# A change to a kernel

A Trainium2 kernel in raw Bass. Each change is traced through the code before it is run; then its result is given, and at the end why.

## The inputs

From the reference program:

~~~python
D_MODEL = 1024
BATCH = 1
SEQ = 256
DEPTH = 2
CHUNK = 64
Q_BLOCK = 128
P_DIM = 256
MLA_HEADS = 8
MLA_NOPE = 64
MLA_ROPE = 32
MLA_V = 64
Q_LORA = 256
KV_LORA = 256
ROPE_BASE = 10000.0
SB_HEADS = 8
SB_DIM = 64
FOX_HEADS = 16
FOX_DIM = 64
D_FF = ((-(-8 * D_MODEL // 3)) + 255) // 256 * 256
DEEPNORM_ALPHA = (2.0 * DEPTH) ** 0.25
DEEPNORM_BETA = (8.0 * DEPTH) ** -0.25
N_EVEN = (DEPTH + 1) // 2
N_ODD = DEPTH // 2
IN_A = Q_LORA + KV_LORA + MLA_ROPE
IN_B = 3 * SB_HEADS * SB_DIM
IN_C = 3 * FOX_HEADS * FOX_DIM + FOX_HEADS
MIX_A = MLA_HEADS * MLA_V + SB_HEADS * SB_DIM
MIX_C = FOX_HEADS * FOX_DIM
DEPTH_2 = 1
D_MIX = D_MODEL
RET_HEADS = 4
RET_DK = 128
RET_DV = 128
RET_CHUNK = 128
NSA_HEADS = 8
NSA_KV_GROUPS = 2
NSA_HPG = NSA_HEADS // NSA_KV_GROUPS
NSA_DH = 64
CMP_LEN = 32
CMP_STRIDE = 16
CMP_HID = 256
SEL_BLOCK = 64
SEL_TOPN = 16
WINDOW = 512
FORCED_SCORE = 1e9
ROPE_THETA = 10000.0
PEER_HEADS = 8
PEER_NKEYS = 128
PEER_TOPK = 16
PEER_DQ = 256
def setup_inputs(seed=0):
    out = dict(first_inputs(seed))
    for name, value in second_inputs(seed + 1).items():
        if name != "x":
            out[name + "_2"] = value
    return out
def setup_inputs(seed=0):
    import zlib
    import numpy as np
    out = dict(_drawn_inputs(seed))
    spreads = {}
    factors = {'a_q_norm': 8.0,
     'a_kv_norm': 8.0,
     'ple_b_gate': 8.0,
     'b_ada_2': 3.448,
     'g_norm_mix_2': 8.0,
     'pe_cmp_k_2': 8.0,
     'pe_cmp_v_2': 8.0,
     'w_cmp_k1_2': 3.569,
     'b_cmp_k1_2': 8.0,
     'w_cmp_k2_2': 3.546,
     'b_cmp_v1_2': 40.966,
     'g_norm_ffn_2': 7.647,
     'g_norm_final_2': 7.789}
    for name, (base, spread) in spreads.items():
        noise = np.random.default_rng([zlib.crc32(name.encode()), seed]).standard_normal(out[name].shape)
        drawn = base * np.exp(spread * noise) if base else spread * noise
        out[name] = __import__('jax').numpy.asarray(drawn.astype(out[name].dtype))
    for name, factor in factors.items():
        out[name] = (out[name] * factor).astype(out[name].dtype)
    return out
~~~

## The kernel

This version passes the check below. Parts that the changes do not touch are left out, as marked.

~~~python
from contextlib import ExitStack
import numpy as np
import concourse.bass as bass
from concourse import mybir
F32 = mybir.dt.float32
F32R = mybir.dt.float32r
U32 = mybir.dt.uint32
ALU = mybir.AluOpType
ACT = mybir.ActivationFunctionType
AX = mybir.AxisListType
ENG = mybir.EngineType
P = 128
S = 256
NT = S // P
D = 1024
KD = D // P
HALF = 512
# ... lines 18 to 20 left out
NH = 8
DH = 64
# ... lines 23 to 27 left out
NCB = (S - 32) // 16 + 1
CMPH = 256
NE = 128
PH = 8
TOPK = 16
FIRST = 36
TB = 4
ROUTES = S // TB
LEAD = FIRST + ROUTES
RING = 3
AHEAD = 3
BODY = 2 * RING
PIECE = 1024
# ... lines 41 to 43 left out
EARLY = {}
# ... lines 45 to 61 left out
class Lane:
    def __init__(self, nc, engine, name):
        self.e, self.sem, self.n, self.seen = engine, nc.alloc_semaphore(f"{name}_done"), 0, {}
    def did(self, instruction):
        instruction.then_inc(self.sem, 1)
        self.n += 1
        return (self.sem, self.n)
    def wait(self, *results):
        for r in results:
            if r is None:
                continue
            sem, value = r
            if self.seen.get(id(sem), 0) < value:
                self.e.wait_ge(sem, value)
                self.seen[id(sem)] = value
def build(nc, a, out):
    sp = nc.sync
    pe, act = Lane(nc, nc.tensor, "pe"), Lane(nc, nc.scalar, "act")
    dve, pool = Lane(nc, nc.vector, "dve"), Lane(nc, nc.gpsimd, "pool")
    T, C, V, G = pe.e, act.e, dve.e, pool.e
    lanes = (pe, act, dve, pool)
    base = ExitStack()
    def barrier(who=lanes):
        for lane in who:
            lane.wait(*[(o.sem, o.n) for o in lanes if o.n], used_to_now())
# ... lines 87 to 90 left out
    def load(engine, dst, src, name):
        sem = nc.alloc_semaphore(f"ld_{name}")
        engine.dma_start(dst, src).then_inc(sem, 16)
        return (sem, 16)
    banks = base.enter_context(nc.psum_tensor("bank", [P, 8 * HALF], F32))
    bank = [banks[:, i * HALF:(i + 1) * HALF] for i in range(8)]
    keep = sb(base, "keep", [P, KEEP["_size"]])
    vec = sb(base, "vec", [P, VEC["_size"]])
    x = sb(base, "x", [P, NT, D])
    xs = sb(base, "xs", [P, KD, 2, S], F32R)
    xh, xl = xs[:, :, 0, :], xs[:, :, 1, :]
    ring = [sb(base, f"ring{i}", [P, PIECE]) for i in range(RING)]
    wh = [sb(base, f"wh{i}", [P, PIECE], F32R) for i in range(AHEAD)]
    wl = [sb(base, f"wl{i}", [P, PIECE], F32R) for i in range(AHEAD)]
    mod = sb(base, "mod", [P, 6 * KD])
    gains = sb(base, "gains", [P, 2 * KD])
    nhalf = sb(base, "nhalf", [P, 4])
    ident = keep[:, slice(*KEEP["ident"])]
    iota = keep[:, slice(*KEEP["iota"])]
    ones = keep[:, slice(*KEEP["ones"])]
# ... lines 111 to 113 left out
    pieces = stream.shape[0]
    landed = [nc.alloc_semaphore(f"piece_landed{i}") for i in range(RING)]
    s_high = nc.alloc_semaphore("piece_high")
    s_low = nc.alloc_semaphore("piece_low")
    s_used = nc.alloc_semaphore("piece_used")
    def load_piece(slot, q):
        src = stream[bass.ds(q, 1)].rearrange("a p n -> (a p) n")
        sp.dma_start(ring[slot][:, :], src).then_inc(landed[slot], 16)
    pos = {"q": 0}
    def used_to_now():
        return (s_used, pos["q"]) if pos["q"] else None
    def split_high(q, i=None):
        s, rounds = (0, 0) if i is None else (i * BODY, i * (BODY // RING))
        slot = q % RING
        C.wait_ge(landed[slot], rounds * 16 + 16 * (q // RING + 1))
        if q >= AHEAD:
            C.wait_ge(s_used, s + (q - AHEAD + 1))
        C.activation(wh[q % AHEAD][:, :], ring[slot][:, :], ACT.Copy).then_inc(s_high, 1)
    def split_low(q, i=None, low=V):
        s = 0 if i is None else i * BODY
        slot = q % RING
        low.wait_ge(s_high, s + (q + 1))
        low.tensor_tensor(wl[q % AHEAD][:, :], ring[slot][:, :], wh[q % AHEAD][:, :],
                          ALU.subtract).then_inc(s_low, 1)
# ... lines 138 to 145 stand in the diff
        q = pos["q"]
        piece_ops(q, 0, products)
        pos["q"] = q + 1
        if hold and held["from"] is None:
            held["from"] = q
        if held["from"] is None:
            split_high(q + AHEAD)
        if meantime:
            meantime((s_used, q + 1))
        if held["from"] is None:
            split_low(q + AHEAD, low=low)
            ada_step()
        return (s_used, q + 1)
    def held_pieces():
        return range(held["from"], pos["q"])
# ... lines 161 to 166 left out
            ada_step()
    def mm3(o, left, right, start, stop):
        T.matmul(o, left[0], right[0], start=start, stop=False, skip_group_check=True)
        T.matmul(o, left[0], right[1], start=False, stop=False, skip_group_check=True)
        return T.matmul(o, left[1], right[0], start=False, stop=stop, skip_group_check=True)
    operand = {"ready": [], "first": None}
    def need_x(k):
        if k == 0 and operand["first"]:
            pe.wait(operand["first"])
        elif operand["ready"]:
            pe.wait(operand["ready"][k // 2])
    first_token = {}
    def two_k(dst, j, nk, left, need, hold=False, by_token=False, meantime=None):
        def products(h, l):
            ks = (2 * j, 2 * j + 1)
# ... lines 182 to 187 stand in the diff
                    first_token["done"] = pe.did(last)
            return last
        return step(products, hold=hold, meantime=meantime)
    def no_need(k):
        pass
    def project(left, nk, dst, width=HALF, need=no_need, hold=False, by_token=False):
        if width == HALF:
            for j in range(nk // 2):
                done = two_k(dst, j, nk, left, need_x if left[0] is xh else need, hold and 2 * j + 2 == nk,
                             by_token and 2 * j + 2 == nk)
            return done
        def products(h, l):
            for k in range(nk):
                for t in range(NT):
                    ts = slice(t * P, (t + 1) * P)
                    last = mm3(dst[t], (left[0][:, k, ts], left[1][:, k, ts]),
# ... lines 204 to 206 left out
    def feature_piece(dst, low=V):
        def products(h, l):
            for k in range(KD):
                need_x(k)
                last = mm3(dst, (h[:, k * P:(k + 1) * P], l[:, k * P:(k + 1) * P]),
                           (xh[:, k, :], xl[:, k, :]), k == 0, k == KD - 1)
            return last
        return step(products, low)
# ... lines 215 to 219 left out
    def ada_now():
# ... lines 221 to 223 left out
        if n < 6 * KD:
            act.wait(ada["done"][n - 2] if n >= 2 else None)
            C.dma_start(ada["tile"][n % 2][:, :], a["w_ada"][n]).then_inc(ada["sem"][n % 2], 16)
        if n >= 1:
# ... lines 228 to 230 left out
            ada["done"].append(dve.did(V.tensor_tensor_reduce(
                out=t[:, :], in0=t[:, :], in1=ada["silu_c"][:, :], scale=1.0, scalar=0.0,
                op0=ALU.mult, op1=ALU.add, accum_out=mod[:, m:m + 1])))
# ... lines 234 to 237 left out
    def turn_halves(src, dst_banks, first, second):
        out = []
        for t, normed in ((0, first), (1, second)):
            for k in range(KD):
# ... lines 242 to 244 left out
                if t == 1 and k % 2:
                    out.append(pe.did(last))
        return out
    def split_banks(banks, turned, gain, bias, tmp, lows):
        operand["ready"] = []
        highs = []
        for j in range(len(banks) + 1):
            if j == 0:
# ... lines 253 to 255 left out
                g1 = act.did(C.activation(tmp[:, 1, :], banks[0][:, S:2 * S], ACT.Identity, bias=bias(1), scale=gain(1)))
# ... lines 257 to 259 left out
                operand["first"] = dve.did(V.tensor_tensor(xl[:, 0, :], tmp[:, 0, :], xh[:, 0, :], ALU.subtract))
                C.wait_ge(*g1)
                highs.append((act.did(C.activation(xh[:, 1, :], tmp[:, 1, :], ACT.Copy)), None))
            elif j < len(banks):
# ... lines 264 to 267 left out
                g = act.did(C.activation(tmp[:, k + 1, :], banks[j][:, S:2 * S], ACT.Identity, bias=bias(k + 1),
                                         scale=gain(k + 1)))
                act.wait(g)
                src = tmp[:, k:k + 2, :]
                highs.append((act.did(C.activation(xh[:, 2 * j:2 * j + 2, :], src, ACT.Copy)), src))
            if j > 0:
# ... lines 274 to 276 left out
                if i == 0:
                    lo = dve.did(V.tensor_tensor(xl[:, 1, :], tmp[:, 1, :], xh[:, 1, :], ALU.subtract))
                else:
                    lo = dve.did(V.tensor_tensor(xl[:, 2 * i:2 * i + 2, :], src, xh[:, 2 * i:2 * i + 2, :], ALU.subtract))
                operand["ready"].append(lo)
                if i in lows:
                    q = held["from"] + lows.index(i)
                    split_low(q + AHEAD)
                    if q + 1 < pos["q"]:
                        split_high(q + 1 + AHEAD)
        held_over()
    def rsqrt(dst, src, eps_added):
        pool.wait(eps_added)
        return pool.did(G.tensor_tensor(dst, src, nhalf[:, 0:src.shape[1]], ALU.pow))
# ... lines 291 to 296 left out
        gs = slice(g * HALF, (g + 1) * HALF)
# ... lines 298 to 307 left out
    def layer_norm(z, st, first, y, src, turn_banks, g, b, lows, meanwhile=None):
        r0 = token_scale(st, 0, residual_half(z, st, 1, 0, first, src[0]))
# ... lines 310 to 313 left out
        V.wait_ge(*r0)
# ... lines 315 to 317 left out
        for gs in (slice(0, HALF), slice(HALF, D)):
            n0.append(act.did(C.activation(z[:, 0, gs], z[:, 0, gs], ACT.Identity, bias=ln_nbias[:, 0:1],
                                           scale=ln_rstd[:, 0:1])))
        r1 = token_scale(st, 1, s1)
        V.wait_ge(*r1)
        n1 = []
        for gs in (slice(0, HALF), slice(HALF, D)):
# ... lines 325 to 332 left out
    def rms_begin(ss, n, squared):
        sv0, src = rms["sv0"], ss[:, :, 0]
        V.wait_ge(*squared)
# ... lines 336 to 339 left out
        rms["first"] = dve.did(V.tensor_scalar(sv0[:, :], src, 1.0 / D, 1e-6, ALU.mult, ALU.add))
        rms["powers"] = {}
    def rms_token(ss, n, t, squared):
        V.wait_ge(*rms["first"])
        V.wait_ge(*squared)
        e = dve.did(V.scalar_tensor_tensor(rms["sv"][:, t:t + 1], ss[:, t, n:n + 1], 1.0 / D, rms["sv0"][:, t:t + 1],
                                           ALU.mult, ALU.add))
# ... lines 347 to 349 left out
        gs = slice(g * HALF, (g + 1) * HALF)
# ... lines 351 to 374 left out
    def apart(v, ts, lo=0, n=None):
# ... lines 376 to 381 left out
    def values_T(o, w, v, first=True, last=True):
# ... lines 383 to 387 left out
    def deliver(j, b, done):
        src = b[:, :].rearrange("p (a t) -> p a t", a=2)
        act.wait(done)
# ... lines 391 to 394 left out
    def softmax_stream(units, mask, scale, scores, turns, outs, taken, give, masked, fill, opened=None, closing=None,
# ... lines 396 to 419 left out
        for st in range(len(units) + 3):
            u = st
            if u < len(units):
# ... lines 423 to 429 left out
                masked[u] = dve.did(V.scalar_tensor_tensor(sc[u % 2][:, :], b[:, 0:384], scale, mask,
# ... lines 431 to 435 left out
                C.activation(pr[u % 3][:, 0:P], sc[u % 2][:, 0:P], ACT.Exp, bias=nm[:, u, 0:1],
                             accum_out=sums[:, u, 0:1])
                expd[u] = act.did(C.activation(pr[u % 3][:, P:384], sc[u % 2][:, P:384], ACT.Exp,
                                               bias=nm[:, u, 1:2], accum_out=sums[:, u, 1:2]))
# ... lines 440 to 442 left out
            if 0 <= u < len(units):
# ... lines 444 to 448 left out
                lane = dve if u % 2 else act
                lane.wait(turned[u], valued.get(u - 2))
# ... lines 451 to 459 left out
            if 0 <= u < len(units):
                h, _, _, v, _, first, last_of_head, _ = units[u]
                b = outs[h // 4 % len(outs)]
                T.wait_ge(*moved[u])
                if h % 4 == 0 and first:
# ... lines 465 to 467 left out
                valued[u] = pe.did(values_T(head_region(b, h), pt[u % 2], v, h % 2 == 0 and first and not opened,
# ... lines 469 to 473 left out
    def pair_turn(dst, src, ready, banks, scale=1.0, lane=None):
        done = {}
        for j in range(len(src) // 2):
            b = banks[j % len(banks)]
            pe.wait(*ready, done.get(j - len(banks)))
            for kk in range(2):
                for t in range(NT):
                    s = src[2 * j + kk](t)
                    last = T.transpose(b[0:s.shape[1], kk * S + t * P:kk * S + (t + 1) * P], s, ident)
# ... lines 483 to 485 left out
            if lane is dve:
                V.wait_ge(*tr)
                done[j] = dve.did(V.tensor_copy(dst[0:rows, 2 * j:2 * j + 2, :], src_))
            else:
                C.wait_ge(*tr)
                done[j] = act.did(C.activation(dst[0:rows, 2 * j:2 * j + 2, :], src_, ACT.Copy, scale=scale))
        return done[len(src) // 2 - 1]
    early = ExitStack()
    con = sb(early, "con", [P, EARLY["_size"]])
    def cst(nm_, lo=0, n=None):
        b0, e0 = EARLY[nm_]
        return con[:, b0 + lo:(e0 if n is None else b0 + lo + n)]
    layers = ExitStack()
    rows = sb(layers, "rows", [P, 5, D])
    ada["tile"] = [sb(layers, f"ada{i}", [P, D]) for i in range(2)]
    ada["sem"] = [nc.alloc_semaphore(f"ada_landed{i}") for i in range(2)]
    ada["silu_c"] = sb(layers, "silu_c", [P, D])
    ada["done"] = []
    xt_f = sb(layers, "x_feature_major", [P, KD, S])
    z = sb(layers, "z", [P, NT, D])
    ln_mv = sb(layers, "ln_mv", [P, NT, 2])
    ln_var = sb(layers, "ln_var", [P, NT])
    ln_rstd = sb(layers, "ln_rstd", [P, NT])
# ... lines 509 to 519 stand in the diff
            load_piece(u, RING * i + u)
    for q in range(pieces - pieces % RING, pieces):
        sp.wait_ge(s_low, q - RING + 1)
        load_piece(q % RING, q)
    zero_set = dve.did(V.memset(z[:, 0, 0:S], 0.0))
    half_set = dve.did(V.memset(nhalf[:, :], -0.5))
    T.wait_ge(*zero_set)
    for _ in range(11):
        idle = T.matmul(bank[7][:, 0:S], z[:, 0, 0:P], z[:, 0, 0:S], start=True, stop=True, skip_group_check=True)
    idled = pe.did(idle)
    for j in range(KD // 2):
        js = slice(2 * j, 2 * j + 2)
        act.wait(ld_xt[j])
        hi = act.did(C.activation(xh[:, js, :], xt_f[:, js, :], ACT.Copy))
# ... lines 534 to 540 stand in the diff
        G.wait_ge(s_used, used)
        return load(G, dst, src, nm_)
    def load_tables(used, first, after):
        lo, hi = EARLY[first][0], EARLY[after][0] if after else EARLY["_size"]
        return load_behind(used, con[:, lo:hi], a["early"][:, lo:hi], f"tables_{first}")
    ld_rope = load_tables(1, "cos_a", "chunked")
    later = {}
    def mixer_a():
        scope = ExitStack()
        sbv = xt_f[:, :, :].rearrange("p (t k) s -> p t (k s)", t=NT)
        va = z
        qT = sb(scope, "qa_T", [P, NH, S])
        kT = sb(scope, "ka_T", [P, NH, S])
        sqT = sb(scope, "sbq_T", [P, NH, S])
        skT = sb(scope, "sbk_T", [P, NH // 2, S])
        lz = sb(scope, "sb_l", [P, NH, 384])
# ... lines 557 to 561 left out
        cn = sb(scope, "c_n", [P, NT, HALF])
        ss = sb(scope, "c_ss", [P, 2 * NT])
        sv = sb(scope, "c_sv", [P, 2 * NT])
# ... lines 565 to 570 left out
        rt = [sb(scope, f"rope_a{i}", [P, HALF]) for i in range(2)]
# ... lines 572 to 577 left out
        def sb_piece(kind, m, b, free):
# ... lines 579 to 583 left out
            else:
                act.wait(sq_zero)
                for odd in range(2):
                    rs = slice(odd * DH, (odd + 1) * DH)
                    moved[kind, m] = act.did(C.activation(sqT[rs, 2 * m + odd, :], bank[b][rs, 0:S], ACT.Copy, scale=DH ** -0.5))
# ... lines 589 to 592 left out
        def sb_first(h, b, free):
# ... lines 594 to 598 left out
            ex[h] = act.did(C.activation(lz[:, h, :], az[h % 2][:, :], ACT.Exp, scale=-1.0))
        y = project((xh, xl), KD, bank[0:2])
        for lane in lanes:
            lane.wait(ld_keep, ld_rope, ld_vec, half_set)
        C.wait_ge(*y)
        for t in range(NT):
            for c in range(2):
                sq = act.did(C.activation(cn[:, t, c * 256:(c + 1) * 256], bank[t][:, c * 256:(c + 1) * 256],
                                          ACT.Square, accum_out=ss[:, 2 * t + c:2 * t + c + 1]))
        V.wait_ge(*sq)
        e = dve.did(V.tensor_scalar(sv[:, :], ss[:, :], 1.0 / 256, 1e-6, ALU.mult, ALU.add))
        r = rsqrt(sr[:, :], sv[:, :], e)
# ... lines 611 to 613 left out
        for t in range(NT):
            normed.append(dve.did(V.tensor_tensor(
# ... lines 616 to 624 left out
        for j in range(2):
            for kk in range(2):
                for t in range(NT):
                    k = 2 * j + kk
                    last = T.transpose(bank[3 + j][:, kk * S + t * P:kk * S + (t + 1) * P], cn[:, t, k * P:(k + 1) * P], ident)
            turned.append(pe.did(last))
# ... lines 631 to 637 left out
        c_in = dve.did(V.tensor_tensor(cl[:, :, :], cT, ch[:, :, :], ALU.subtract))
# ... lines 639 to 682 left out
        q2 = pair_turn(qT[:, 4:8, :], [lambda t, h=h: qa[:, t, h, :] for h in range(4, 8)], [q1], [bank[7], bank[0]])
# ... lines 684 to 702 left out
        for lane in (pe, dve):
            lane.wait(later["masks"])
# ... lines 705 to 713 left out
        def sb_softplus(h):
            V.wait_ge(*scored[h])
            dve.wait(ln)
            s1 = dve.did(V.scalar_tensor_tensor(lz[:, h, :], zb[h % 2][:, 0:384], 0.0, lz[:, h, :], ALU.max, ALU.add))
# ... lines 718 to 759 left out
    def mixer_c(st, norm):
# ... lines 761 to 778 left out
        def give(j, b, done):
            src = b[:, :].rearrange("p (a t) -> p a t", a=2)
            C.wait_ge(*done)
# ... lines 782 to 784 left out
        def v_piece(c, half, b):
            def products(h, l):
                for kk in range(4):
                    k = 4 * half + kk
                    need_x(k)
                    for t in range(NT):
                        ts = slice(t * P, (t + 1) * P)
# ... lines 792 to 890 left out
        for lane in (act, dve, pool):
            lane.wait(*before_norm)
        inner.close()
        scope.close()
    def ffn(st, scope, layer):
# ... lines 896 to 899 left out
        s_silu = nc.alloc_semaphore(f"silu_done{layer}")
        s_gate = nc.alloc_semaphore(f"gate_steps{layer}")
# ... lines 902 to 907 left out
        def products_side_by_side():
            T.wait_ge(s_low, q0 + 2)
            for k in range(KD):
                need_x(k)
                for piece in range(2):
                    h, l = wh[(q0 + piece) % AHEAD], wl[(q0 + piece) % AHEAD]
                    last = wide(bank[3 * piece], k, h, l)
                    if k == KD - 1:
                        last.then_inc(s_used, 1)
        def tile(u, i):
# ... lines 918 to 923 left out
            for piece, g in ((0, ga), (1, gb)):
# ... lines 925 to 938 left out
                if piece == 0:
                    C.wait_ge(s_used, s + (q + 1))
# ... lines 941 to 947 left out
            C.wait_ge(s_used, s + (q + 2))
# ... lines 949 to 961 left out
            V.tensor_tensor(lrow, hf[u % 3][:, :], hrow, ALU.subtract).then_inc(s_gate, 1)
# ... lines 963 to 967 left out
        for u in range(9):
# ... lines 969 to 973 left out
            if u < 4:
                xd = x_block(u % 2, u // 2, 0)
# ... lines 976 to 1008 left out
    def ple(scope, layer, p_in, product0, ss):
        u = sb(scope, f"ple_u{layer}", [P, NT, D])
        sig, done, ready = {}, {}, []
# ... lines 1012 to 1026 left out
        def square(g, t):
            gs = slice(g * HALF, (g + 1) * HALF)
            C.wait_ge(*done[t, g])
            return act.did(C.activation(z[:, t, gs], x[:, t, gs], ACT.Square, accum_out=ss[:, t, g:g + 1]))
        def turn_half(g):
            out = []
            for t in range(NT):
                T.wait_ge(*done[max(t, 1 - g), g])
# ... lines 1035 to 1075 left out
        T.wait_ge(*done[1, 0])
# ... lines 1077 to 1095 left out
    def conditioning():
        assert ada["next"] > 6 * KD
        V.wait_ge(*ada["done"][-1])
# ... lines 1099 to 1106 left out
    for layer in range(2):
# ... lines 1108 to 1110 left out
        def norm1(first, y, src, layer=layer, st=st):
# ... lines 1112 to 1131 left out
        first, y, sums, p_in = ffn(st, scope, layer)
# ... lines 1133 to 1139 left out
        ss = sb(scope, f"rms_ss{layer}", [P, NT, 4])
# ... lines 1141 to 1144 left out
    def rms_operand(which, src, banks, dst, tmp):
        rr, r = rms["rr"], rms["powers"]
        C.wait_ge(*r[0])
        n0 = []
        for gs in (slice(0, HALF), slice(HALF, D)):
# ... lines 1150 to 1153 left out
        for gs in (slice(0, HALF), slice(HALF, D)):
# ... lines 1155 to 1163 left out
    def diagonals(dg, col):
        for k in range(KD):
            d_ = dve.did(V.tensor_scalar(dg[:, k, :], ident, mod[:, col + k:col + k + 1], None, ALU.mult))
# ... lines 1167 to 1186 left out
    QC = 256
# ... lines 1188 to 1238 left out
    def quarter(b, left, k0, need, by_token=False, meantime=None):
        two_banks = isinstance(b, tuple)
        def products(h, l):
            for n_ in range(8):
                t, kk = (n_ // 4, n_ % 4) if by_token else (n_ % 2, n_ // 2)
                need(k0 + kk)
                k, ts, cs = k0 + kk, slice(t * P, (t + 1) * P), slice(kk * QC, (kk + 1) * QC)
# ... lines 1246 to 1274 left out
        added[n] = added["last"] = pool.did(G.tensor_tensor(rot[r][:, :, :].rearrange("p t c -> p (t c)"), rtab[0][:, :],
                                                            rtab[1][:, :], ALU.add))
    def turn_quarter(n, r, b, dst, free):
        pe.wait(added[n], free)
        for kk in range(2):
# ... lines 1280 to 1335 left out
    def windows_low(n):
        V.wait_ge(*added["high", n])
# ... lines 1338 to 1371 left out
    quarter(bank[6], (xh, xl), 0, need_x, meantime=lambda y: windows_low("vc"))
# ... lines 1373 to 1378 left out
        last = T.transpose(bank[5][:, S + t * 32:S + t * 32 + 3 * NH], gt_f[:, t * P:(t + 1) * P], ident[0:3 * NH, 0:3 * NH])
# ... lines 1380 to 1387 left out
    def give(j, b, done):
        src = b[:, :].rearrange("p (a t) -> p a t", a=2)
        C.wait_ge(*done)
# ... lines 1391 to 1425 left out
    def cmp_values(b):
# ... lines 1427 to 1433 left out
        for g in range(2):
            for hh_i in range(4):
                r0 = 32 * hh_i
# ... lines 1437 to 1449 left out
    def cmp_scores(b):
# ... lines 1451 to 1458 left out
        for t in range(NT):
            d_ = dve.did(V.scalar_tensor_tensor(
# ... lines 1461 to 1463 left out
        V.wait_ge(*d_)
        d_ = dve.did(V.tensor_reduce(cmx[:, :, :], sc_[:, :, :, :], AX.X, ALU.max))
        V.wait_ge(*d_)
        for t in range(NT):
            d_ = dve.did(V.tensor_tensor(sc_[:, t, :, :], sc_[:, t, :, :], cmx[:, t, :].unsqueeze(2).broadcast_to([P, NH, NCB]),
                                         ALU.subtract))
        C.wait_ge(*d_)
        cmp_in["exp"] = act.did(C.activation(sc_[:, :, :, :], sc_[:, :, :, :], ACT.Exp))
    def cmp_weights():
        V.wait_ge(*cmp_in["exp"])
        dve.wait(z1)
        for t in range(NT):
            d_ = dve.did(V.tensor_tensor(pc_[:, t, :, 0:NCB], sc_[:, t, :, :],
                                         cst("cmp_01", t * NCB, NCB).unsqueeze(1).broadcast_to([P, NH, NCB]), ALU.mult))
        V.wait_ge(*d_)
        d_ = dve.did(V.tensor_reduce(csm[:, :, :], pc_[:, :, :, :], AX.X, ALU.add))
        V.wait_ge(*d_)
# ... lines 1481 to 1522 left out
    def ret_stats(c):
        V.wait_ge(*copied["values", c])
        for h in (2 * c, 2 * c + 1):
            for t in range(NT):
                c0 = t * QC + h % 2 * P
                d_ = dve.did(V.bn_stats(rst[:, t, h, :], bank[5 + c][:, c0:c0 + P]))
        V.wait_ge(*d_)
        for h in (2 * c, 2 * c + 1):
            for t in range(NT):
                d_ = dve.did(V.bn_aggr(rmv[:, t, h, :], rst[:, t, h, :]))
        V.wait_ge(*d_)
# ... lines 1534 to 1548 left out
        gs = slice(c * QC, (c + 1) * QC)
# ... lines 1550 to 1555 left out
        for kk in range(2):
# ... lines 1557 to 1565 left out
    def out_piece(g, half, free=None, by_token=False, meantime=None):
        pe.wait(free)
        return quarter(outs_of[g], (mh, ml), 4 * half, lambda k: pe.wait(split_mix[k // 2]), by_token, meantime)
# ... lines 1569 to 1662 left out
    for h in range(NH):
        own = slice(0, P) if h % 2 else slice(DH, 3 * DH)
# ... lines 1665 to 1676 left out
    summed, squared = {}, {}
    dve.wait(ga1_done)
    def residual_quarter(g, y):
        gs = slice(g * QC, (g + 1) * QC)
# ... lines 1681 to 1685 left out
    def square_quarter(g, t, ready):
        gs = slice(g * QC, (g + 1) * QC)
        C.wait_ge(*ready)
        act.wait(squared.get((g - 2, t)))
        c0 = g % 2 * QC
        squared[g, t] = act.did(C.activation(rmix[:, t, c0:c0 + QC], x[:, t, gs], ACT.Square, accum_out=ss2[:, t, g:g + 1]))
# ... lines 1692 to 1702 left out
    gs = slice(3 * QC, D)
    V.wait_ge(*first_token["done"])
    m = dve.did(V.tensor_tensor(resid[1][:, 0, :], outs_of[3][0][:, 0:QC], ga1[:, gs], ALU.mult))
    V.wait_ge(*m)
    xd = dve.did(V.tensor_tensor(x[:, 0, gs], x[:, 0, gs], resid[1][:, 0, :], ALU.add))
# ... lines 1708 to 1712 left out
    xd = dve.did(V.tensor_tensor(x[:, 1, gs], x[:, 1, gs], resid[1][:, 1, :], ALU.add))
# ... lines 1714 to 1718 left out
    xg = sb(scope, "x_gained", [P, KD, S])
# ... lines 1720 to 1724 left out
    WA = sb(peer, "weighted", [P, NE, S])
# ... lines 1726 to 1748 left out
    s_gelu = nc.alloc_semaphore("gelu_done")
    q0 = pos["q"] + 2 * PH
    def down(q, s, u, n, first=False):
# ... lines 1752 to 1759 left out
    s_right = nc.alloc_semaphore("right_half_copied")
    s_whole = nc.alloc_semaphore("halves_added")
# ... lines 1762 to 1777 left out
    def lead_tile(u, i):
# ... lines 1779 to 1781 left out
        C.wait_ge(s_used, n + (q0 + u + 1))
# ... lines 1783 to 1787 left out
    def feature_pair(dst):
        q = pos["q"]
        T.wait_ge(s_low, q + 2)
        for k in range(KD):
            need_x(k)
            for i in range(2):
# ... lines 1794 to 1796 left out
                if k == KD - 1:
                    last.then_inc(s_used, 1)
# ... lines 1799 to 1802 left out
    for st in range(2 * PH + 3):
# ... lines 1804 to 1806 left out
        elif 2 <= ph < 2 * PH:
            pe.wait(moved.get(ph - 3))
            if ph == 2:
                G.wait_ge(s_low, pos["q"] + AHEAD)
# ... lines 1811 to 1859 left out
    for lo, n_a, n_b in ((0, 1, 16), (1, 3, 8), (4, 4, 4), (8, 8, 1)):
# ... lines 1861 to 1875 left out
    place, order = bank[7][:, 0:S], bank[7][:, S:2 * S]
# ... lines 1877 to 1914 left out
    s1 = dve.did(V.tensor_tensor(W3, TV, TV[:, :, 0:1].broadcast_to([P, NT * PH, TOPK]), ALU.subtract))
# ... lines 1916 to 1937 left out
    s_oi = nc.alloc_semaphore("onehots_done")
    s_oj = nc.alloc_semaphore("onehot_j_weighted")
    s_wp = nc.alloc_semaphore("route_product")
    s_wc = nc.alloc_semaphore("route_copied")
    s_wm = nc.alloc_semaphore("route_multiplied")
    s_late = nc.alloc_semaphore("late_tile_weighed")
    s_act = nc.alloc_semaphore("late_tile_copied_tokens")
# ... lines 1945 to 1969 left out
    def route_copy(g):
        lo = FIRST + min(g + 1, ROUTES - 1)
        C.wait_ge(s_wp, g + 1)
        C.activation(WA[:, lo:NE, TB * g:TB * g + TB], by_tile(g)[:, lo:NE, :], ACT.Copy).then_inc(s_wc, 1)
# ... lines 1974 to 1979 left out
    def late_whole(g):
        C.wait_ge(s_used, q1 + g + 1)
# ... lines 1982 to 1984 left out
    def late_gelu(g):
# ... lines 1986 to 1990 left out
        C.activation(WA[:, v, n:S], act_g[v % 3][:, n:S], ACT.Gelu_apprx_tanh).then_inc(s_gelu, 1)
        if n:
            C.activation(act_g[v % 3][:, 0:n], act_g[v % 3][:, 0:n], ACT.Gelu_apprx_tanh).then_inc(s_act, 1)
    def late_weigh(g):
        v, n = FIRST + g, TB * g
        if g == ROUTES - 1:
            V.wait_ge(s_gelu, LEAD)
            V.tensor_tensor(WA[:, v, :], WA[:, v, :], act_g[v % 3][:, :], ALU.mult).then_inc(s_late, 1)
# ... lines 1999 to 2001 left out
        V.tensor_tensor(WA[:, v, 0:n], WA[:, v, 0:n], act_g[v % 3][:, 0:n], ALU.mult).then_inc(s_late, 1)
# ... lines 2003 to 2014 left out
    V.wait_ge(s_low, q1 + AHEAD)
    for g in range(ROUTES - 1):
# ... lines 2017 to 2030 left out
        split(q1 + g + AHEAD)
# ... lines 2032 to 2045 left out
    def two_parts(u, last):
        if not last:
            return wah[u % 3][:, :], wal[u % 3][:, :]
        return xh[:, u % 3, :], xl[:, u % 3, :]
    s_weighed = nc.alloc_semaphore("tile_weighed")
    s_parts = nc.alloc_semaphore("weighted_parts")
    def tile_row(j, n):
        return WA[:, j, :] if isinstance(n, int) else WA[:, bass.ds(n + j, 1), :].rearrange("p a t -> p (a t)")
    def weigh(q, s, u, n, first=False):
        g, v = act_g[u % 3], u + LEAD
        C.wait_ge(s_used, s + (q + 1))
        if not first:
# ... lines 2058 to 2063 left out
    def parts(u, n, used, s, last=False):
        if used is not None:
            V.wait_ge(s_used, s + used)
        high, low = two_parts(u, last)
        V.tensor_copy(high, tile_row(u, n)).then_inc(s_parts, 1)
        V.wait_ge(s_parts, n * 2 + (2 * u + 1))
        V.tensor_tensor(low, tile_row(u, n), high, ALU.subtract).then_inc(s_parts, 1)
    summed_up = {}
    def up(q, s, u, n, last=False):
        T.wait_ge(s_parts, n * 2 + (2 * u + 2))
        plain = isinstance(n, int)
        high, low = two_parts(u, last)
        def products(h, l):
            for t in range(NT):
                ts = slice(t * P, (t + 1) * P)
                for g in range(2):
                    gs = slice(g * HALF, (g + 1) * HALF)
                    last = mm3(bank[2 * g + t][:, :], (high[:, ts], low[:, ts]), (h[:, gs], l[:, gs]),
                               plain and u == 0, plain and u == NE - 1)
                    if plain and u == NE - 1 and (t, g) != (NT - 1, 1):
                        summed_up[t, g] = pe.did(last)
            return last
        piece_ops(q, s, products)
    def pair(u, i):
        n, s = (0, 0) if i is None else (i * PB, i * BODY)
        q = q1 + 2 * u
        down_wide(q, s, u + LEAD, n)
        split(q + AHEAD, i)
        weigh(q, s, u, n, first=i is None and u < 3)
        V.wait_ge(s_weighed, n + u)
        parts(u + 1, n, None if i is None and u < 2 else q - 2, s)
        if i is None and u == 0:
            T.wait_ge(s_wm, ROUTES)
        up(q + 1, s, u, n)
        split(q + 1 + AHEAD, i)
    parts(0, 0, None, 0)
    split(q1 + g + AHEAD)
    late_whole(g)
    late_gelu(g)
    late_weigh(g - 1)
    late_weigh(g)
    q1 = q1 + ROUTES
    C.wait_ge(s_late, ROUTES - 1)
    PB = BODY // 2
    for u in range(PB):
        pair(u, None)
    with nc.Fori(1, (NE - LEAD) // PB, engines=(ENG.PE, ENG.Activation, ENG.DVE)) as i:
        for u in range(PB):
            pair(u, i)
# ... lines 2113 to 2118 stand in the diff
        if i is not None or u + 2 < NE:
            parts(u + 2, n, q, n, last=True)
        up(q, n, u, n, last=i is not None or v > 0)
        if i is not None or q + AHEAD < pieces:
            split(q + AHEAD, i)
    V.wait_ge(s_weighed, NE - LEAD)
    parts(NE - LEAD + 1, 0, q2 - 1, 0, last=True)
    for v in range(BODY):
        last_tile(v, None)
    with nc.Fori(1, LEAD // BODY - 1, engines=(ENG.PE, ENG.Activation, ENG.DVE)) as i:
        for v in range(BODY):
# ... lines 2130 to 2184 stand in the diff
    peer.close()
def constants():
    t = np.arange(S)
    idx = np.arange(P)
    def token_major(m):
        return np.concatenate([m[:P, :P], m[P:, :P], m[P:, P:]], 1)
    def key_major(m):
        return np.concatenate([m[:P, :P].T, m[P:, :P].T, m[P:, P:].T], 1)
    def rope_table(d):
        f = np.float32
        inv = 1.0 / (f(10000.0) ** (np.arange(0, d, 2, dtype=f) / f(d)))
        ang = t.astype(f)[:, None] * inv[None, :].astype(f)
        c, s = np.cos(ang), np.sin(ang)
        both = lambda v: v.reshape(NT, P, d).transpose(1, 0, 2).reshape(P, NT * d)
        return both(np.concatenate([c, c], 1)), both(np.concatenate([-s, s], 1))
    causal = np.where(t[None, :] <= t[:, None], 0.0, -BIG)
# ... lines 2201 to 2211 left out
    parts = {"causal": token_major(causal), "chunked": token_major(chunked),
# ... lines 2213 to 2216 left out
    early = np.concatenate([parts[n] for n in EARLY if n != "_size"], 1).astype(np.float32)
    keep = np.concatenate([np.eye(P), np.broadcast_to(idx[None, :], (P, P)), np.ones((P, P))], 1).astype(np.float32)
    return keep, early
def two_tiles(w):
    k, n = w.shape
    return w.reshape(k // 256, 2, P, n // HALF, HALF).transpose(3, 0, 2, 1, 4).reshape(-1, P, PIECE)
def four_tiles(w):
    return w.reshape(-1, 4, P, 256).transpose(0, 2, 1, 3).reshape(-1, P, PIECE)
def quarters(w):
    return np.concatenate([four_tiles(w[:, c:c + 256]) for c in range(0, w.shape[1], 256)])
def eight_tiles(w):
    w = np.pad(w, ((0, 0), (0, -w.shape[1] % P)))
    return w.reshape(KD, P, -1, P).transpose(2, 1, 0, 3).reshape(-1, P, PIECE)
def between(a, b):
    return np.stack([a, b], 1).reshape(-1, P, PIECE)
def fox(w, w_out):
    def heads(m):
        return [eight_tiles(w[:, D * i + m * P:D * i + (m + 1) * P]) for i in range(2)]
    v = [four_tiles(w[:, 2 * D + c * 256:2 * D + (c + 1) * 256]) for c in range(4)]
    return [eight_tiles(w[:, 3 * D:]), v[0], *heads(0), *heads(1), heads(2)[0], heads(2)[1], v[1], *heads(3), *heads(4), v[2],
            *heads(5), *heads(6), v[3], *heads(7), w_out[[0, 1, 2, 4, 5, 6, 3, 7]]]
def layouts(i):
# ... lines 2239 to 2242 left out
    uq_rope = np.pad(uq[:, :, NOPE:].reshape(2, P, 256).transpose(1, 0, 2).reshape(1, P, HALF), ((0, 0), (0, 0), (0, HALF)))
# ... lines 2244 to 2248 left out
    kv = w2_in[:, 2560:3328].reshape(D, 6, P)
    down = g["peer_down_2"][0].reshape(NE, NE, KD, P).transpose(1, 3, 2, 0).reshape(NE, P, PIECE)
    up = g["peer_up_2"][0].reshape(NE, NE, D).transpose(1, 0, 2)
    experts = np.concatenate([down[:LEAD], between(down[LEAD:], up[:NE - LEAD]), up[NE - LEAD:]])
    seq = [two_tiles(a_in[:, :512]), eight_tiles(a_in[:, 512:544]), *stick[0:2],
# ... lines 2254 to 2258 left out
           quarters(w2_in[:, 2048:2560]), *[four_tiles(kv[:, pair].reshape(D, 256)) for pair in ([0, 2], [1, 3], [4, 5])],
# ... lines 2260 to 2279 left out
    return {
        "stream": stream, "keep": keep, "early": early,
        "vec": np.concatenate([vec[n] for n in VEC if n != "_size"], 1),
        "x_tm": x.reshape(NT, P, D).transpose(1, 0, 2), "x_fm": x.T.reshape(KD, P, S).transpose(1, 0, 2),
# ... lines 2284 to 2286 left out
        "c": g["c_2"], "w_ada": g["w_ada_2"][0].T.reshape(6 * KD, P, D), "cmp2": cmp2,
# ... lines 2288 to 2300 left out
~~~

## The check

Each version is built for the chip and then run in the instruction-level simulator with its race detector on. The run must end, and the outputs must be finite and agree with the reference within bounds. A version can fail by a data race, a semaphore race, a deadlock, NaN or inf, wrong values, a read of memory that it has not written, or a refusal by the build. The simulator fills memory that was never written with NaN and refuses most reads of bytes that still belong to an earlier tile.

## Change 1, to the kernel above

~~~diff
--- before.py
+++ after.py
@@ -138,8 +138,21 @@
     def split(q, i=None, low=V):
         split_high(q, i)
         split_low(q, i, low)
+    s_half = nc.alloc_semaphore("first_half_high")
+    s_half_low = nc.alloc_semaphore("first_half_low")
+    def first_split(q):
+        C.wait_ge(landed[q], 16)
+        C.activation(wh[q][:, 0:HALF], ring[q][:, 0:HALF], ACT.Copy).then_inc(s_half, 1)
+        C.activation(wh[q][:, HALF:PIECE], ring[q][:, HALF:PIECE], ACT.Copy).then_inc(s_high, 1)
+        V.wait_ge(s_half, q + 1)
+        V.tensor_tensor(wl[q][:, 0:HALF], ring[q][:, 0:HALF], wh[q][:, 0:HALF], ALU.subtract).then_inc(s_half_low, 1)
+        V.wait_ge(s_high, q + 1)
+        V.tensor_tensor(wl[q][:, HALF:PIECE], ring[q][:, HALF:PIECE], wh[q][:, HALF:PIECE], ALU.subtract).then_inc(s_low, 1)
     def piece_ops(q, s, products):
-        T.wait_ge(s_low, s + (q + 1))
+        if q >= AHEAD or s:
+            T.wait_ge(s_low, s + (q + 1))
+        else:
+            T.wait_ge(s_half_low, q + 1)
         products(wh[q % AHEAD], wl[q % AHEAD]).then_inc(s_used, 1)
     held = {"from": None}
     def step(products, low=V, hold=False, meantime=None):
@@ -182,6 +195,8 @@
             for a_, b_ in ((0, 0), (0, 1), (1, 0), (1, 1)):
                 t, kk = (a_, b_) if by_token else (b_, a_)
                 need(ks[kk])
+                if pos["q"] < AHEAD and (t, kk) == (0, 1):
+                    T.wait_ge(s_low, pos["q"] + 1)
                 k, ts, cs = ks[kk], slice(t * P, (t + 1) * P), slice(kk * HALF, (kk + 1) * HALF)
                 last = mm3(dst[t], (left[0][:, k, ts], left[1][:, k, ts]), (h[:, cs], l[:, cs]), k == 0, k == nk - 1)
                 if by_token and t == 0 and kk == 1:
@@ -509,11 +524,11 @@
     ln_nbias = sb(layers, "ln_nbias", [P, 1])
     def load_pair(j):
         return load(sp, xt_f[:, 2 * j:2 * j + 2, :], a["x_fm"][:, 2 * j:2 * j + 2, :], f"x_fm{j}")
-    ld_xt = [load_pair(0)]
-    load_piece(0, 0)
-    ld_xt += [load_pair(j) for j in range(1, KD // 2)]
-    for q in range(1, RING):
+    ld_xt = []
+    for q in range(RING):
+        ld_xt.append(load_pair(q))
         load_piece(q, q)
+    ld_xt.append(load_pair(RING))
     with sp.Fori(1, pieces // RING) as i:
         for u in range(RING):
             sp.wait_ge(s_low, RING * i + (u - RING + 1))
@@ -534,7 +549,7 @@
         dve.wait(hi)
         operand["ready"].append(dve.did(V.tensor_tensor(xl[:, js, :], xt_f[:, js, :], xh[:, js, :], ALU.subtract)))
         if j < AHEAD:
-            split(j)
+            first_split(j)
     ld_keep = load(C, keep[:, :], a["keep"], "keep")
     ld_vec = load(C, vec[:, :], a["vec"], "vec")
     def load_behind(used, dst, src, nm_):
@@ -2113,6 +2128,18 @@
     for u in range((NE - LEAD) // PB * PB, NE - LEAD):
         pair(u, None)
     q2 = q1 + 2 * (NE - LEAD)
+    def last_up(q, u, t, g, first, last):
+        if first:
+            T.wait_ge(s_parts, 2 * u + 2)
+            T.wait_ge(s_low, q + 1)
+        high, low = two_parts(u, True)
+        h, l = wh[q % AHEAD], wl[q % AHEAD]
+        ts, gs = slice(t * P, (t + 1) * P), slice(g * HALF, (g + 1) * HALF)
+        done = mm3(bank[2 * g + t][:, :], (high[:, ts], low[:, ts]), (h[:, gs], l[:, gs]), False, u == NE - 1)
+        if last:
+            done.then_inc(s_used, 1)
+        elif u == NE - 1:
+            summed_up[t, g] = pe.did(done)
     def last_tile(v, i):
         n = 0 if i is None else i * BODY
         u, q = NE - LEAD + v, q2 + v
@@ -2130,55 +2157,91 @@
             last_tile(v, i)
     ga2_diag = WA[:, 12:16, :].rearrange("p j (a n) -> p (j a) n", a=2)
     dg2 = diagonals(ga2_diag, 5 * KD)
-    for v in range((LEAD // BODY - 1) * BODY, LEAD):
+    for v in range((LEAD // BODY - 1) * BODY, LEAD - 3):
         last_tile(v, None)
-        if v == LEAD - 3:
+        if v == LEAD - 4:
             ga2, ga2_done = row_of(WA[:, 16:20, :].rearrange("p j t -> p (j t)"), ga2_diag, dg2)
+    parts(NE - 1, 0, q2 + LEAD - 3, 0, last=True)
+    order = [(0, 0, 0), (0, 0, 1), (0, 1, 0), (1, 0, 0), (1, 0, 1), (2, 0, 0), (2, 0, 1), (1, 1, 0), (2, 1, 0),
+             (0, 1, 1), (1, 1, 1), (2, 1, 1)]
+    for v, t, g in order:
+        last_up(q2 + LEAD - 3 + v, NE - 3 + v, t, g, (t, g) == (0, 0), (t, g) == (1, 1))
     g_slot = pieces % RING
     G.wait_ge(s_low, pieces - RING + 1)
     ld_g = load(G, ring[g_slot][:, :], a["g_final"].broadcast_to([P, D]), "g_final")
     pos["q"] = q2 + LEAD
     assert pos["q"] == pieces
     summed_up[NT - 1, 1] = (s_used, pieces)
-    y = WA[:, 0:8, :].rearrange("p j t -> p (j t)").rearrange("p (t d) -> p t d", t=NT)
+    def token_rows(lo):
+        return WA[:, lo:lo + 8, :].rearrange("p j t -> p (j t)").rearrange("p (t d) -> p t d", t=NT)
+    y, xg = token_rows(0), token_rows(20)
     ss = WA[:, 8, 0:2 * NT].rearrange("p (t g) -> p t g", t=NT)
     sv, rr = WA[:, 9, 0:2 * NT].rearrange("p (t g) -> p t g", t=NT), WA[:, 10, 0:NT]
     grow = ring[g_slot]
-    squared = {}
+    scaled, xd, squared, gained, power = {}, {}, {}, {}, {}
     s_out = nc.alloc_semaphore("out_written")
+    def half(g):
+        return slice(g * HALF, (g + 1) * HALF)
+    def last_scaled(t, g):
+        V.wait_ge(*summed_up[t, g])
+        scaled[t, g] = dve.did(V.tensor_tensor(y[:, t, half(g)], bank[2 * g + t][:, :], ga2[:, half(g)], ALU.mult))
     def last_sum(t, g):
-        gs = slice(g * HALF, (g + 1) * HALF)
-        V.wait_ge(*summed_up[t, g])
-        d_ = dve.did(V.tensor_tensor(y[:, t, gs], bank[2 * g + t][:, :], ga2[:, gs], ALU.mult))
-        V.wait_ge(*d_)
-        xd = dve.did(V.tensor_tensor(x[:, t, gs], x[:, t, gs], y[:, t, gs], ALU.add))
-        C.wait_ge(*xd)
-        squared[t, g] = act.did(C.activation(y[:, t, gs], x[:, t, gs], ACT.Square, accum_out=ss[:, t, g:g + 1]))
-    def last_scale(t):
+        V.wait_ge(*scaled[t, g])
+        xd[t, g] = dve.did(V.tensor_tensor(x[:, t, half(g)], x[:, t, half(g)], y[:, t, half(g)], ALU.add))
+    def last_square(t, g):
+        C.wait_ge(*xd[t, g])
+        squared[t, g] = act.did(C.activation(y[:, t, half(g)], x[:, t, half(g)], ACT.Square, accum_out=ss[:, t, g:g + 1]))
+    def last_gain(lane, t, g):
+        lane.wait(xd[t, g], ld_g)
+        gained[t, g] = lane.did(lane.e.tensor_tensor(xg[:, t, half(g)], x[:, t, half(g)], grow[:, half(g)], ALU.mult))
+    def mean_first(t):
         V.wait_ge(*squared[t, 0])
-        m = dve.did(V.tensor_scalar(sv[:, t, 0:1], ss[:, t, 0:1], 1.0 / D, 1e-6, ALU.mult, ALU.add))
+        return dve.did(V.tensor_scalar(sv[:, t, 0:1], ss[:, t, 0:1], 1.0 / D, 1e-6, ALU.mult, ALU.add))
+    def mean_whole(t, m):
         V.wait_ge(*squared[t, 1])
         V.wait_ge(*m)
-        e = dve.did(V.scalar_tensor_tensor(sv[:, t, 1:2], ss[:, t, 1:2], 1.0 / D, sv[:, t, 0:1], ALU.mult, ALU.add))
+        return dve.did(V.scalar_tensor_tensor(sv[:, t, 1:2], ss[:, t, 1:2], 1.0 / D, sv[:, t, 0:1], ALU.mult, ALU.add))
+    def last_power(t, e):
         G.wait_ge(*e)
-        return pool.did(G.tensor_tensor(rr[:, t:t + 1], sv[:, t, 1:2], nhalf[:, 0:1], ALU.pow))
-    def last_out(t, g, r):
-        gs = slice(g * HALF, (g + 1) * HALF)
-        V.wait_ge(*r)
-        f_ = dve.did(V.scalar_tensor_tensor(y[:, t, gs], x[:, t, gs], rr[:, t:t + 1], grow[:, gs], ALU.mult, ALU.mult))
-        sp.wait_ge(*f_)
-        sp.dma_start(out[t * P:(t + 1) * P, gs], y[:, t, gs]).then_inc(s_out, 16)
-    dve.wait(ga2_done, ld_g)
+        power[t] = pool.did(G.tensor_tensor(rr[:, t:t + 1], sv[:, t, 1:2], nhalf[:, 0:1], ALU.pow))
+    def store(t, g, done):
+        sp.wait_ge(*done)
+        sp.dma_start(out[t * P:(t + 1) * P, half(g)], xg[:, t, half(g)]).then_inc(s_out, 16)
+    def out_by_act(t, g):
+        C.wait_ge(*power[t])
+        C.wait_ge(*gained[t, g])
+        own = xg[:, t, half(g)]
+        store(t, g, act.did(C.activation(own, own, ACT.Copy, scale=rr[:, t:t + 1])))
+    def out_by_dve(t, g):
+        V.wait_ge(*power[t])
+        V.wait_ge(*gained[t, g])
+        own = xg[:, t, half(g)]
+        store(t, g, dve.did(V.tensor_scalar(own, own, rr[:, t:t + 1], None, ALU.mult)))
+    dve.wait(ga2_done)
+    last_scaled(0, 0)
     last_sum(0, 0)
+    last_square(0, 0)
+    last_gain(pool, 0, 0)
+    last_scaled(0, 1)
+    m0 = mean_first(0)
     last_sum(0, 1)
+    last_square(0, 1)
+    last_scaled(1, 0)
+    last_power(0, mean_whole(0, m0))
+    last_gain(pool, 0, 1)
     last_sum(1, 0)
-    r0 = last_scale(0)
+    last_square(1, 0)
+    out_by_act(0, 0)
+    last_scaled(1, 1)
+    m1 = mean_first(1)
     last_sum(1, 1)
-    last_out(0, 0, r0)
-    r1 = last_scale(1)
-    last_out(0, 1, r0)
-    last_out(1, 0, r1)
-    last_out(1, 1, r1)
+    last_square(1, 1)
+    last_gain(dve, 1, 0)
+    last_power(1, mean_whole(1, m1))
+    out_by_act(0, 1)
+    last_gain(dve, 1, 1)
+    out_by_act(1, 0)
+    out_by_dve(1, 1)
     sp.wait_ge(s_out, 16 * 2 * NT)
     barrier()
     scope.close()
~~~

### Trace

1. The diff in order:
   - Hunk 1: `first_split`, semaphores `s_half` and `s_half_low`; `piece_ops` waits on `s_half_low` for pieces 0 to 2.
   - Hunk 2: `two_k` gains a wait on `s_low` inside the products.
   - Hunk 3: load order of `x_fm` pairs and pieces 0 to 2 on SP.
   - Hunk 4: `split(j)` becomes `first_split(j)`.
   - Hunk 5: `last_up`, one region of a last tile, banks 0 to 3.
   - Hunk 6: tiles 125 to 127 interleaved, `row_of` moved, a new tail with `xg` in WA rows 20 to 27 and work on Pool, ACT and DVE.

2. Hunk 1, split. For q=0, ACT waits `landed[0]` at 16 and writes `wh[0][:,0:512]` (`s_half`=1), then columns 512 to 1023 (`s_high`=1). DVE waits `s_half`≥1, subtracts the first half (`s_half_low`=1), waits `s_high`≥1, subtracts the second (`s_low`=1). q=2 ends with all four at 3. Each piece still gives one `s_high` and one `s_low`, so later counts such as `s + (q + 1)` hold.
   Could SP overwrite ring[0] while the first subtract reads? SP waits `s_low`≥1 for piece 3, raised by the later DVE instruction. The Trainium skill's PSUM page calls the VectorE queue strict FIFO, and the ACT copy of both halves was awaited by DVE before that. Closed.

3. Which products consume pieces 0 to 2? `two_tiles(a_in[:, :512])` gives 1024/256 = 4 pieces at the head of `seq`, and the first `project((xh, xl), KD, bank[0:2])` runs `two_k` for j=0..3. So pieces 0, 1 and 2 all pass through `two_k`, where the extra wait lives.
   With `by_token` False, the pairs run (a,b)=(0,0): t=0,kk=0; (0,1): t=1,kk=0; (1,0): t=0,kk=1; (1,1): t=1,kk=1. Columns for kk=0 are 0:512, covered by `s_half_low`. The condition `(t, kk) == (0, 1)` fires at the third, before any read of columns 512 up. `pos["q"]` is still q there, since `step` advances it after `piece_ops`. The wait value q+1 is right. In loops q is far above 3, so `q >= AHEAD` decides before a symbolic `s` is tested.

4. Hunk 3: the loop gives pair 0, piece 0, pair 1, piece 1, pair 2, piece 2, then `load_pair(RING)` = pair 3. `ld_xt` has four entries, indices 0 to 3, as KD//2 = 4 needs. Pieces land on ring 0, 1, 2. ACT takes pair j, then piece j, which is also the issue order. Nothing waits in reverse.

5. Tail arithmetic: LEAD=36+64=100, BODY=6, 100//6=16. The Fori covers v=6..89, the plain loop now v=90..96. At v=96, u=124: `parts(126, 0, q2+96)`, `up` of tile 124, `split(q2+99)`, which is the last piece as pieces=q2+100. Does anyone still form parts of 127? `parts(NE - 1, 0, q2 + LEAD - 3, ...)` waits `s_used`≥q2+97, the end of piece q2+96 (tile 124). Slot 127%3=1 equals 124%3=1, so the overwritten xh/xl slot is free. The count is what tile 125 issued before.

6. `row_of` now follows tile 124 and has its own WA rows 16 to 19; its body is left out. `dg2` is issued earlier, and on PE it stands before every `last_up`, on DVE before `parts(127)`; neither printed dependency points backwards.

7. `last_up`: (t,g)=(0,0) is the first entry of each v: positions 1, 4, 6. Each waits `s_parts` at 252, 254, 256 and `s_low` at q+1. (1,1) closes each v at positions 10, 11, 12, after the other three of its v, so `s_used` rises to q2+98, 99, 100 in order. Banks by 2g+t: bank 0 gets v 0,1,2; bank 2 gets 0,1,2; bank 1 gets 0,1,2; bank 3 gets 0,1,2. Each tile contributes once, all with start False, so no `has_written` bit is cleared. `summed_up` is set at u=127 for three regions, and (1,1) takes `(s_used, pieces)`.
   Can PE still write a bank that DVE reads? `scaled[0,0]` reads bank 0 after its last matmul; remaining PE writes go to banks 2, 1, 3. Each later read waits its own bank's last matmul. No collision.

8. wh slots for q2+97..99 stay intact: no split follows q2+99, whose ACT write waits `s_used`≥q2+97. The `g_final` load waits `s_low`≥pieces-2, meaning piece pieces-3, the last in that ring slot, has been split. Correct.

9. New buffer `xg` in WA rows 20 to 27: disjoint from y (0 to 7), ss/sv/rr (8 to 10), diagonal (12 to 15), ga2 (16 to 19). Last readers of those rows are DVE `parts(20..27)`, far earlier in its queue. Pool's first write waits `xd[0,0]`, a later DVE result, so the order is carried. The rebinding of `xg` and `order` happens after earlier uses were emitted.

10. Tail queues. DVE: scaled00, sum00, scaled01, mean_first0 (square00), sum01, scaled10, mean_whole0 (square01), sum10, scaled11, mean_first1 (square10), sum11, gain10, mean_whole1 (square11), gain11, final11. ACT: square00, 01, 10, out00, square11, out01, out10. Pool: gain00, power0, gain01, power1. Is there a cycle? square11 stands behind out00, which needs power0 and gain00; power0 needs mean_whole0, which needs square01, earlier on ACT. gain01 needs sum01, already past. out01 needs gain01; out10 needs power1, from mean_whole1, from square11, earlier on ACT. SP stores in the order 00, 01, 10, 11. No cycle.

11. Reads and writes there: Square writes y only after `xd` read it; `xg` is scaled in place after `gained` and `power`; `grow` is awaited by both `last_gain` lanes. rr columns 0 and 1 are separate bytes. `s_out` reaches 64 and only the full 64 is awaited.

12. Legality: Pool's multiply has three SBUF operands. DVE `tensor_scalar(own, own, rr, None, mult)` has the form in `diagonals`. ACT Copy with `scale=rr[:, t:t+1]`: the Trainium skill's ScalarE page gives scale as an immediate or a [128,1] pointer operand, and Copy is a plain function there. The builder's treatment of a pointer scale on Copy is the one small unknown. Values: x·g·r equals x·r·g up to rounding.

13. No fault follows from the printed lines. The riskiest access is PE reading half-split pieces, closed by `T.wait_ge(s_low, pos["q"] + 1)` before kk=1; next is `xg` over WA, closed by the wait on `xd`. The forecast is a pass.

Verdict before the run: it passes the check (chance of passing: 88 in 100).

### Result

The version passed the check. It also gave the right result on a Trainium2 chip.

## Why change 1 passed

A near version deadlocked:

~~~text
DeadlockException: Deadlock detected!
simulate(): machine quiescent with 4 timeline(s) still parked — deadlock:
  The program has branches, so an instruction said to be still to come may never run.
  Core 0: PE is stuck at I-15819 (EventSemaphore, just after kernel.py:184): piece_used (Sem109) is 528 and must be >= 529. Everything found on this core that adds to it has run; PE I-15739 (Matmult, kernel.py:184) is the last in program order.
  Core 0: DVE is stuck at I-15829 (EventSemaphore, just after kernel.py:2218): piece_used (Sem109) is 528 and must be >= 529. Everything found on this core that adds to it has run; PE I-15739 (Matmult, kernel.py:184) is the last in program order.
[cut]
~~~

From that version to this one:

~~~diff
--- before.py
+++ after.py
@@ -2137,8 +2137,8 @@
         ts, gs = slice(t * P, (t + 1) * P), slice(g * HALF, (g + 1) * HALF)
         done = mm3(bank[2 * g + t][:, :], (high[:, ts], low[:, ts]), (h[:, gs], l[:, gs]), False, u == NE - 1)
-        if u == NE - 1:
+        if last:
+            done.then_inc(s_used, 1)
+        elif u == NE - 1:
             summed_up[t, g] = pe.did(done)
-        elif last:
-            done.then_inc(s_used, 1)
     def last_tile(v, i):
         n = 0 if i is None else i * BODY
@@ -2172,4 +2172,5 @@
     pos["q"] = q2 + LEAD
     assert pos["q"] == pieces
+    summed_up[NT - 1, 1] = (s_used, pieces)
     def token_rows(lo):
         return WA[:, lo:lo + 8, :].rearrange("p j t -> p (j t)").rearrange("p (t d) -> p t d", t=NT)
~~~

The easiest place to break is the piece count at the end. `piece_ops` used to give each of the last tiles' pieces one `s_used` increment through `.then_inc(s_used, 1)`. `last_up` replaces it for the last three tiles, so each tile must still raise `s_used` once, on its final region. The line that keeps this is `if last: done.then_inc(s_used, 1)`, tested before `elif u == NE - 1`. For the final tile, region (1, 1) takes the first branch. `summed_up[NT - 1, 1] = (s_used, pieces)` then gives DVE a token for that region.

The near version tested `u == NE - 1` first. The final tile's (1, 1) matmul therefore took `pe.did(done)`, and its `s_used` increment was lost. The message says `piece_used` is 528 and must be at least 529, with everything found that adds to it already run. Tile 126 brought it to 528, so `pieces` is 529.

The waiters are likely `barrier()`, which makes each of the four lanes wait for `used_to_now()`, that is `(s_used, pos["q"])` with `pos["q"] == pieces`. Four timelines were parked, which fits; the message names PE and DVE. The rule, from the code and the message, is that a wait for the piece total needs one increment per piece.

The trace in hindsight. Step 7 decided it: it counts `s_used` rising to "q2+98, 99, 100 in order", and q2+100 is `pieces`. It does not name the closing `barrier()`, whose `used_to_now()` needs that total; step 13 ranked the half-split pieces and `xg` as riskier.

Step 6 is loose: "`dg2` is issued earlier, and on PE it stands before every `last_up`". The printed body of `diagonals` issues its multiplies through `dve.did`, so `dg2` is DVE work there; the PE part would belong to `row_of`, whose body is left out, and the step rests on it.

The other recounts hold. The result settles the doubt in step 12 about a pointer scale on `ACT.Copy`: the build, the simulator and the chip accepted it.

To carry over. When a specialised routine replaces the shared one for the last pieces, count its semaphore increments up to the total that the final barrier awaits, and check the branch order for the very last piece.
